# A change to a kernel

A Trainium2 kernel in raw Bass. Each change is traced through the code before it is run; then its result is given, and at the end why.

## The inputs

From the reference program:

~~~python
D_MODEL = 1024
BATCH = 1
SEQ = 256
DEPTH = 2
CTX_LEN = 256
GRID_W = 64
EPS = 1e-6
A_HEADS = 4
A_QK = 128
A_V = 256
A_WIDTH = A_HEADS * A_V
A_CHUNK = 64
F_BIAS_LO = 3.0
F_BIAS_HI = 6.0
B_HEADS = 8
B_QK = 64
B_V = 128
B_WIDTH = B_HEADS * B_V
B_QBLOCK = 128
ROPE_AXIS_DIM = B_QK // 2
ROPE_THETA = 10000.0
C_GROUPS = 4
C_GROUP_DIM = 256
C_WIDTH = C_GROUPS * C_GROUP_DIM
N_BRANCH = 3
COL_SIZES = (
    A_HEADS * A_QK, A_HEADS * A_QK, A_WIDTH, 4 * A_HEADS, A_WIDTH, A_WIDTH,
    B_HEADS * 2 * B_QK, B_HEADS * 2 * B_QK, B_WIDTH, B_WIDTH,
    C_WIDTH, C_WIDTH,
    N_BRANCH * D_MODEL,
)
D_IN = 2 * A_HEADS * A_QK + 3 * A_WIDTH + 4 * A_HEADS + 4 * B_HEADS * B_QK + 2 * B_WIDTH + 2 * C_WIDTH + N_BRANCH * D_MODEL
HEAD_DIM = 64
MEM_LEN = 256
Q_BLOCK = 128
NEG = -1e30
A_HEADS_2 = 8
A_KV_HEADS = 2
B_KV_HEADS = 2
B_WINDOW = 128
C_HEADS = 8
C_Q_RANK = 256
C_KV_RANK = 128
C_NOPE = 64
C_ROPE = 32
C_V = 64
D_HEADS = 8
D_WIN_R = 8
D_WIN_C = 16
X_HEADS = 4
def setup_inputs(seed=0):
    out = dict(first_inputs(seed))
    for name, value in second_inputs(seed + 1).items():
        if name != "x":
            out[name + "_2"] = value
    return out
def setup_inputs(seed=0):
    import zlib
    import numpy as np
    out = dict(_drawn_inputs(seed))
    spreads = {}
    factors = {'norm_w': 7.103,
     'a_norm_w': 8.0,
     'q_norm_w': 8.0,
     'k_norm_w': 8.0,
     'lambda_q1': 6.69,
     'lambda_k1': 5.162,
     'lambda_q2': 5.05,
     'lambda_k2': 6.487,
     'subln_w': 8.0,
     'g_mix_2': 3.146,
     'g_qa_2': 8.0,
     'g_ka_2': 8.0,
     'sink_b_2': 64.0,
     'g_cq_2': 8.0,
     'g_ckv_2': 8.0,
     'rpb_d_2': 4.803,
     'g_xq_2': 7.324,
     'g_mem_2': 4.435,
     'g_ffn_2': 3.16}
    for name, (base, spread) in spreads.items():
        noise = np.random.default_rng([zlib.crc32(name.encode()), seed]).standard_normal(out[name].shape)
        drawn = base * np.exp(spread * noise) if base else spread * noise
        out[name] = jnp.asarray(drawn.astype(out[name].dtype))
    for name, factor in factors.items():
        out[name] = (out[name] * factor).astype(out[name].dtype)
    return out
~~~

## The kernel

This version passes the check below. Parts that the changes do not touch are left out, as marked.

~~~python
import math
from contextlib import ExitStack
import numpy as np
import concourse.bass as bass
from concourse import mybir
F32 = mybir.dt.float32
F32R = mybir.dt.float32r
I32 = mybir.dt.int32
ALU = mybir.AluOpType
ACT = mybir.ActivationFunctionType
AX = mybir.AxisListType.X
EPS = 1e-6
# ... lines 13 to 22 left out
    def add(tag, parts, k0=0, kn=8, kind="conv"):
# ... lines 24 to 158 left out
def program(nc, wpk, xin, memt, vec, tabs, tabs2, rpb, out):
    units = plan_units()
    place, seen_tags = {}, {}
    for u, (tag, kind, *_) in enumerate(units):
# ... lines 163 to 169 left out
    words = [kn * sum(len(p[2]) for p in parts) for _, _, _, kn, parts in units]
    ctx = ExitStack()
    with ctx:
# ... lines 173 to 176 left out
        PS = ctx.enter_context(nc.psum_tensor("PS", [128, 8, 512], F32))
# ... lines 178 to 203 left out
        dve_step = signal("dve_step")
# ... lines 205 to 215 left out
        ident, o1024, o64, o128, o256, one = (tab(n) for n in (128, 1, 2, 1, 4, 4))
# ... lines 217 to 221 left out
        rope2d, rope1d, ropec, winm = (tab(512).rearrange("p (t c) -> p t c", t=2) for _ in range(4))
# ... lines 223 to 232 left out
        def bank(b):
            return PS[:, b]
# ... lines 235 to 274 left out
        Y2, _, GA, GB = (hy(2048 * i, 8, 256) for i in range(4))
# ... lines 276 to 383 left out
        csq, ksq = tm(1024, [2, 256]), tm(768, [1, 256])
        QD, KD, VD, QC, KC, VC_ = tm(7168, [4, 256]), tm(8192, [4, 256]), tm(9216, [2, 512]), tm(2560, [8, 256]), tm(5120, [8, 256]), tm(0, [2, 8, 64])
        def g_of(j):
            return tm(5120 + 512 * (j % 4), [2, 256])
        def gu_bank(j):
            return (j + 2) % 4
        def x_keys(l, h):
            return xk[:, h] if l == 0 else X[:, h, 0:256]
        def x_values(l, h, kb):
            return xv[:, kb, 128 * h:128 * h + 128] if l == 0 else X[:, 4 + 2 * kb + h // 2, 128 * (h % 2):128 * (h % 2) + 128]
        def s_bank(stage, h):
            return (2, 3, 6, 7)[h % 4]
        def y_bank(stage, h):
            if stage[0] == "x":
                return bank(h % 2)
            return bank(h // 2 % 2)
        def outputs_of(stage, p):
            return (2 * p, 2 * p + 1) if stage[0] == "x" else (p,)
        def last_head(stage, i):
            return i if stage[0] == "x" else 2 * i + 1
        y_sb, den_sb = tm(1024, [2, 256]), wtab[:].rearrange("p (a q) -> p a q", a=2)
        def head_rc(h, qt):
            return colS[:, 8 * (h % 4) + 6 + qt:8 * (h % 4) + 7 + qt]
        def stage_of(l):
            return (("ab", "cd")[l], 0)
        def tensor_program(P):
            free = {}
            def mm(o, l, r, start=True, stop=True):
                return P.x.matmul(o, l, r, start=start, stop=stop)
# ... lines 413 to 418 stand in the diff
                return mm(o, ll, rh, False, stop)
            def weights(u):
                P.wait_ge(lo_split, u)
                return unit_view(wh[:, slot(u)], u), unit_view(wl[:, slot(u)], u)
            def proj_t(o, u, c0, m, hl, ready, k0, kn, t0, n, *events, start=True, stop=True):
                w, v = weights(u)
                for k in range(kn):
                    if ready:
                        P.wait_ge(*ready(k0 + k))
                    t = mm3(o, w[:, k, c0:c0 + m], v[:, k, c0:c0 + m], hl[0][:, k0 + k, t0:t0 + n],
                            hl[1][:, k0 + k, t0:t0 + n], start and k == 0, stop and k == kn - 1)
                t.then_inc(*projected.mark(*events))
            def proj_k(o, u, hl, ready, kn, tt0, *events):
                w, v = weights(u)
                for k in range(kn):
                    if ready:
                        P.wait_ge(*ready(k))
                    t = mm3(o, hl[0][:, k, tt0:tt0 + 128], hl[1][:, k, tt0:tt0 + 128], w[:, k, 0:256], v[:, k, 0:256],
                            k == 0, k == kn - 1)
                t.then_inc(*projected.mark(*events))
            def sums(b, sqs, n, ocol, g, at_, *events):
                for i in range(n // 128):
                    for k, sq in enumerate(sqs):
                        t = mm(bank(b)[:, at_ + g * i:at_ + g * i + g], sq[:, 128 * i:128 * i + 128], ocol,
                               k == 0, k == len(sqs) - 1)
                t.then_inc(*pe_step.mark(*events))
            def spread(b, y, n, g, at_, *events):
                m = 128 // g
                for i in range(n // 128):
                    c = y[:, at_ + g * i:at_ + g * i + g]
                    for q in range(g):
                        t = mm(bank(b)[m * q:m * q + m, 128 * i:128 * i + 128], c[:, q:q + 1].to_broadcast([128, m]), ident)
                t.then_inc(*pe_step.mark(*events))
            def ada_unit(q):
# ... lines 453 to 466 left out
                for k in range(8):
                    j = 32 * (k % 4)
                    t = mm(bank(ada_bank(q))[j:j + 32, 0:256], scv[:, k], w[:, k, 0:256], k < 4, k >= 4)
                t.then_inc(*pe_step.mark(("ada_row", q), ("unit", u)))
            def ada_turn(q):
# ... lines 472 to 478 left out
                for h in range(2):
                    t = mm(bank(3 if q < 8 else 6)[:, 2 * h:2 * h + 2], rows[:, 256 * (q % 2) + 128 * h:256 * (q % 2) + 128 * h + 128], sel)
                t.then_inc(*pe_step.mark(("ada_turned", q)))
            def lam(l):
# ... lines 483 to 485 left out
                mm(bank(6)[:, 0:2], one[0:64, 0:1].to_broadcast([64, 128]), small[0:64, 0:2]).then_inc(*pe_step.mark(("lam", l)))
            def rstd_sums(l):
# ... lines 488 to 491 left out
                else:
                    for k in (0, 7):
                        if k:
                            P.wait_ge(act_step, ("square", 1, 7))
                        for i in range(4):
                            t = mm(bank(2 + i)[:, 0:1], squares[1][k][:, 128 * i:128 * i + 128], o1024[:, 0:1], k == 0, k == 7)
# ... lines 498 to 502 left out
                u = place["mem_k", j]
                w, v = unit_view(wh[:, slot(u)], u), unit_view(wl[:, slot(u)], u)
                for c in range(2):
                    for k in range(8):
                        P.wait_ge(dve_step, ("head_low", k))
                        P.wait_ge(lo_split, (u, 0) if k < cut_of(u) // 256 else u)
                        t = mm3(bank(j)[:, 256 * c:256 * c + 256], w[:, k, 128 * c:128 * c + 128], v[:, k, 128 * c:128 * c + 128],
                                MEM_HL[0][:, k], MEM_HL[1][:, k], k == 0, k == 7)
                    t.then_inc(*projected.mark(("mem_k", j), *([("unit", u)] if c else [])))
            def head_sums():
                P.wait_ge(act_step, ("mem_square", 7))
                P.wait_ge(dve_step, ("mem_squared", 6))
                sums(4, [mem_sqs[0], mem_sqs[7]], 256, o1024[:, 0:1], 1, 0, "mem_sums")
            def head_spread():
                P.wait_ge(dve_step, "mem_root")
                spread(4, colS[:, 60:62], 256, 1, 0, "mem_spread")
            def head_values(j):
                u = place["mem_v", j]
                P.wait_ge(dve_step, ("mem_k", j))
                for i in range(2):
                    proj_k(bank(j)[:, 256 * i:256 * i + 256], u, MEM_HL, None, 8, 128 * i, ("mem_v", j), *([("unit", u)] if i else []))
            def branch_a(l):
                t0, N = lay(l)
                i0 = t0 // 128
                ready = h_ready(l)
                def chunk(o, u, c0, k, a, n, *events):
                    w, v = weights(u)
                    P.wait_ge(*ready(k))
                    t = mm3(o, w[:, k, c0:c0 + 128], v[:, k, c0:c0 + 128], H[0][:, k, a:a + n], H[1][:, k, a:a + n], k == 0, k == 7)
                    if k == 7:
# ... lines 533 to 538 stand in the diff
                        if k == lag and l == 0:
                            P.wait_ge(act_step, ("mem_v", 1))
                        if k >= lag:
                            chunk(bank(0)[:, 0:N], uq, 0, k - lag, t0, N, ("a_q", l, 0))
                            chunk(bank(1), uq, 128, k - lag, 0, 512, ("a_k", l, 0), ("unit", uq))
                def qk_unit(h):
                    u = place["a_qk", 4 * l + h]
                    P.wait_ge(dve_step, ("a_z", l, h - 1, 0))
                    proj_t(bank(0)[:, 0:N], u, 0, 128, H, ready, 0, 8, t0, N, ("a_q", l, h))
                    P.wait_ge(dve_step, ("a_z", l, h - 1, 1))
                    proj_t(bank(1), u, 128, 128, H, ready, 0, 8, 0, 512, ("a_k", l, h), ("unit", u))
                def v_half(h, b):
                    u = place["a_v", 4 * l + h]
                    P.wait_ge(act_step, (("a_q", "a_k")[b], l, h))
                    for i in range(2):
                        proj_k(bank(b)[:, 256 * i:256 * i + 256], u, H, ready, 8, 128 * (2 * b + i), ("a_v", l, h, b),
                               *([("unit", u)] if b else []))
# ... lines 556 to 561 stand in the diff
                for d in range(2):
                    for j in range(4):
                        for q, src in enumerate((a_c[d], a_m[d])):
                            t = P.x.transpose(bank(7 - d)[:, 16 * q + 4 * j:16 * q + 4 * j + 4], src[:, 128 * j:128 * j + 128],
                                              ident[dirs[d], dirs[d]])
                t.then_inc(*pe_step.mark(("a_cols", l)))
                def o_gate(h):
                    u = place["a_o", 4 * l + h]
                    for c in range(2):
                        P.wait_ge(act_step, ("a_v", l, h, c))
                        proj_t(bank(c)[:, 0:N], u, 128 * c, 128, H, ready, 0, 8, t0, N, ("a_o", l, h, c), *([("unit", u)] if c else []))
                o_gate(0)
                for h in range(4):
                    if h:
                        P.wait_ge(dve_step, ("a_h", l, h - 1, 3))
                    for d in range(2):
                        t = mm(bank(2 + d)[:, t0:512], ident[dirs[d], 32 * d + h:32 * d + h + 1].to_broadcast([4, 128]), a_r[d][:, t0:512])
                    t.then_inc(*pe_step.mark(("a_pick", l, h)))
                    P.wait_ge(act_step, ("a_k", l, h))
                    if h:
                        P.wait_ge(dve_step, ("a_y", l, h - 1, 1))
                    else:
                        P.wait_ge(act_step, ("a_cm", l))
                    for j in range(4):
                        lo = a_lo(j, t0)
                        mm(bank(4 + j)[:, lo:512], a_qk[:, 1, 128 * j:128 * j + 128], a_qk[:, 0, lo:512]).then_inc(
                            *pe_step.mark(("a_s", l, h, j)))
                    if h:
                        o_gate(h)
                    u = place["a_z", 4 * l + h]
# ... lines 592 to 597 left out
                    for i in range(i0, 4):
                        if i - i0 == 3:
                            P.wait_ge(dve_step, ("a_h", l, h, i0))
                        for d in range(2):
                            js = a_keys[d][i]
                            for j in js:
                                t = mm(a_banks(l, i)[:, d, 0:257], a_dirs[d][:, j, 128 * i:128 * i + 128], a_v[:, j], j == js[0], j == js[-1])
# ... lines 605 to 664 left out
            def merge_b(l):
                t0, N = lay(l)
                base = B_BASE[l]
                def modulation(j):
                    if (q := ada_at(l, "b", j)) is not None:
                        ada_unit(q)
                        ada_turn(q - 1)
                def value(u, j, ks):
                    w, v = weights(u)
                    c = 128 * (j % 2)
                    if ks[0] == 0:
                        P.wait_ge(dve_step, ("m_value", l, "b", j - 2)) if j >= 2 else P.wait_ge(act_step, ("b_exp", l, *B_ALL[l][-1]))
                    for k in ks:
                        P.wait_ge(dve_step, ("YB", l, "b", k))
                        t = mm3(bank(2 + j % 2)[:, 0:N], w[:, k, c:c + 128], v[:, k, c:c + 128], YB[0][:, k, t0:512], YB[1][:, k, t0:512],
                                k == 0, k == 7)
                    if ks[-1] == 7:
                        t.then_inc(*projected.mark(("m_value", l, "b", j), *([("unit", u)] if c else [])))
                for j in range(8):
                    u = place["m_b", 8 * l + j // 2]
                    slot_b(l, base + j)
                    if j >= 2:
                        P.wait_ge(act_step, ("m_gate", l, "b", j - 2))
                    elif l == 0:
                        P.wait_ge(dve_step, ("b_z", l, 3, j))
                    else:
                        P.wait_ge(*((dve_step, ("b_z", l, 3, 1)) if j == 0 else (act_step, ("b_v", l, 3, 1))))
                    proj_t(bank(j % 2)[:, 0:N], u, 128 * (j % 2), 128, H, h_ready(l), 0, 8, t0, N, ("m_gate", l, "b", j),
                           *([("unit", u)] if j % 2 else []))
                    if j % 2:
                        modulation(j // 2)
                u = place["m_b", 8 * l + 4]
# ... lines 697 to 703 stand in the diff
                for j in range(2, 8):
                    u = place["m_b", 8 * l + 4 + j // 2]
                    value(u, j, range(8))
                    if j % 2:
                        modulation(4 + j // 2)
            def slot_b(l, n):
                t0, N = lay(l)
                if pg := B_OUT[l].get(n):
                    P.wait_ge(dve_step, ("b_yo", l, *pg))
                    P.wait_ge(*free[6])
                    for i in range(4):
                        t = turned(bank(6)[:, 128 * i:128 * i + 128], b_yt[b_group(l, *pg) % 2][:, i])
                    t.then_inc(*pe_step.mark(("b_yt", l, *pg)))
                    free[6] = dve_step, b_out(l, *pg)[1][0]
                if pj := B_SCORES[l].get(n):
                    a, t_, nk = b_tile(l, pj[1])
                    P.wait_ge(act_step, ("b_qk", l, pj[0], a))
                    if before := b_prev(l, *pj):
                        P.wait_ge(act_step, ("b_exp", l, *before))
                    else:
                        P.wait_ge(dve_step, ("m_value", l, "a", 7))
                    for m in range(2):
                        t = mm(bank(2 + m)[:, 0:nk], b_qt[a][64 * m:64 * m + 64, 0, 128 * t_:128 * t_ + 128],
                               b_qt[a][64 * m:64 * m + 64, 1, 0:nk])
                    t.then_inc(*pe_step.mark(("b_s", l, *pj)))
                if pj := B_TURNS[l].get(n):
                    a, t_, nk = b_tile(l, pj[1])
                    P.wait_ge(dve_step, ("b_w", l, *pj))
                    if before := b_prev(l, *pj):
# ... lines 733 to 736 left out
                if pj := B_VALUES[l].get(n):
# ... lines 738 to 743 left out
                    for kb in range(nk // 128):
                        t = mm(bank(5)[:, 128 * i:128 * i + 128], b_wt[pj[1] % 2][:, 128 * kb:128 * kb + 128], b_v[pj[0] % 2][:, kb, a],
                               kb == 0, kb == nk // 128 - 1)
                    t.then_inc(*pe_step.mark(("b_pv", l, *pj)))
            def branch_b(l):
# ... lines 749 to 754 left out
                if l == 0:
                    for t_ in range(2):
                        for c, cols in enumerate((ident, perm1)):
                            mm(bank(6)[:, 128 * c + 64 * t_:128 * c + 64 * t_ + 64], rope1[0:64, c, 128 * t_:128 * t_ + 128],
                               by_half(cols[0:64, 0:64]))
                for c in range(2):
                    t = mm(bank(6)[:, 256 + 64 * c:320 + 64 * c], vcol(("qnw", "knw")[c] + str(l))[0:64].to_broadcast([64, 128]),
                           by_half(ident[0:64, 0:64]))
# ... lines 763 to 798 left out
            def branch_c(l):
# ... lines 800 to 803 left out
                def output(g):
                    P.wait_ge(act_step, ("c_uc", l, g, 0))
                    P.wait_ge(dve_step, ("c_uc", l, g, 1))
                    for kc in range(2):
# ... lines 808 to 810 left out
                        for s in seqs:
                            for a, z, col in ((0, 129, 0), (129, 256, 256)):
                                for c in range(2):
                                    t = mm(bank(6 + kc)[:, 256 * s + a:256 * s + z], CS[:, c, col + 128 * kc:col + 128 * kc + 128],
                                           c_uc[:, c, s, a:z], c == 0, c == 1)
                        t.then_inc(*pe_step.mark(("c_f2", l, g, kc)))
                for g in range(4):
# ... lines 818 to 825 left out
                        if c in seqs:
                            P.wait_ge(act_step, ("c_u", l, g, c))
                        elif g == 0:
                            P.wait_ge(act_step, ("m_gate", l, "b", 6))
                        else:
                            P.wait_ge(act_step, ("c_z", l, g - 1, 0))
                        proj_t(bank(c)[:, 0:N], u, 128 * c, 128, H, ready, 0, 8, t0, N, ("c_z", l, g, c), *([("unit", u)] if c else []))
                    if g:
                        output(g - 1)
                    P.wait_ge(act_step, ("c_u", l, g, 1))
                    for c in range(2):
                        if g:
                            P.wait_ge(dve_step if c else act_step, ("c_uc", l, g - 1, c))
                        else:
                            P.wait_ge(dve_step, ("m_value", l, "b", 6 + c))
                        for s in seqs:
                            for t_ in range(2):
                                t = mm(bank(2 + c)[:, 256 * s:256 * s + 256], c_u[:, 2 * s + t_, 128 * c:128 * c + 128], CS[:, t_, 512:768],
                                       t_ == 0, t_ == 1)
                        t.then_inc(*pe_step.mark(("c_f1", l, g, c)))
                return output
            def project_out(l):
                t0, N = lay(l)
                for j in range(4):
                    u = place["w_out", 4 * l + j]
                    for h in range(2):
                        P.wait_ge(dve_step, ("X", l, 2 * j + h - 2)) if j else P.wait_ge(act_step, ("m_gate", l, "c", 6 + h))
                        proj_t(bank(h)[:, 0:N], u, 128 * h, 128, H, lambda k: (dve_step, ("merged", l, k)), 0, 8, t0, N,
                               ("w_out", l, 2 * j + h), *([("unit", u)] if h else []))
# ... lines 855 to 861 stand in the diff
                P.wait_ge(dve_step, ("squared", name, 6))
                if name == "gmix0":
                    P.wait_ge(dve_step, ("mem", 7))
                sums(6, [sqs[0], sqs[7]], 256, o1024[:, 0:1], 1, 0, (name, "sums"))
            def norm_spread(name):
                P.wait_ge(dve_step, (name, "root"))
                spread(6, inv, 256, 1, 0, (name, "spread"))
            def normed(name):
                return lambda k: (dve_step, (name, k))
            def mem(k):
                return dve_step, ("mem_low", k)
            def two(u, b, hl, ready, event):
                for c in range(2):
                    proj_t(bank(b)[:, 256 * c:256 * c + 256], u, 128 * c, 128, hl, ready, 0, 8, 0, 256, event, *([("unit", u)] if c else []))
            def twok(u, b, hl, ready, event):
                for i in range(2):
                    proj_k(bank(b)[:, 256 * i:256 * i + 256], u, hl, ready, 8, 128 * i, event, *([("unit", u)] if i else []))
            def resid(stage, tag, n_units, kn, cols, first_free):
                l = stage[1]
                for j in range(n_units):
                    u = place[tag, j + (n_units * l if tag == "x_o" else 0)]
                    for i in range(cols // 256):
                        b = i % 2 if cols > 256 else j % 2
                        x = (cols // 256) * j + i
                        P.wait_ge(*first_free(b)) if x < 2 else P.wait_ge(dve_step, (stage, "x", x - 2))
                        for c in range(2):
                            proj_t(bank(b)[:, 256 * c:256 * c + 256], u, 256 * i + 128 * c, 128, Y2, lambda k: (dve_step, (stage, "y", k)),
                                   0, kn, 0, 256, (stage, "x", x), *([("unit", u)] if c and i == cols // 256 - 1 else []))
            def heads(stage, n_heads, qf, kf, vf, ofun, first_s, first_t, ofree, need, between=None):
                def scores(s):
                    for h in (2 * s, 2 * s + 1):
                        need(h)
                        P.wait_ge(*freed(stage, h - 4)) if s >= 2 else first_s(h)
                    for qt in range(2):
                        for h in (2 * s, 2 * s + 1):
                            t = mm(v2(s_bank(stage, h))[:, qt], qf(h, qt), kf(h))
                            if qt:
                                t.then_inc(*pe_step.mark((stage, "s", h)))
                def denominators(p):
                    for h in (2 * p, 2 * p + 1):
                        P.wait_ge(dve_step, (stage, "rc", h))
                        ofree(h)
                    for qt in range(2):
                        for h in (2 * p, 2 * p + 1):
                            m = ofun(h).shape[0]
                            o = 0 if m == 128 else 64 * (h % 2)
                            t = mm(y_bank(stage, h)[o:o + m, 256 + 128 * qt:384 + 128 * qt], head_rc(h, qt).to_broadcast([128, m]), ident)
                            if qt:
                                t.then_inc(*pe_step.mark((stage, "den", h)))
                scores(0)
# ... lines 912 to 917 stand in the diff
                        denominators(s - 2)
                        for h in (2 * s - 4, 2 * s - 3):
                            P.wait_ge(act_step, (stage, "wt", h))
                        for kb in range(2):
                            for h in (2 * s - 4, 2 * s - 3):
                                t = mm(ofun(h), vf(h, kb), SMT[:, h % 2, kb], kb == 0, kb == 1)
                                if kb:
                                    t.then_inc(*pe_step.mark((stage, "pv", h)))
                    if 1 <= s <= n_heads // 2:
                        for h in (2 * s - 2, 2 * s - 1):
                            P.wait_ge(act_step, (stage, "exp", h))
                            P.wait_ge(act_step, (stage, "wt", h - 2)) if s >= 2 else first_t(h)
                            for kb in range(2):
                                for qt in range(2):
                                    t = turned(bank(4 + h % 2)[:, 256 * kb + 128 * qt:256 * kb + 128 * qt + 128],
                                               SM[h % 4][:, qt, 128 * kb:128 * kb + 128])
                            t.then_inc(*pe_step.mark((stage, "wt", h)))
            def memory(i, half, b):
                tag, j = ("x_k", "x_v")[i // 2], i % 2
                u = place[tag, j]
                if tag == "x_k":
                    proj_t(bank(b)[:, 256 * half:256 * half + 256], u, 128 * half, 128, M2, mem, 0, 8, 0, 256, (tag, 0, j),
                           *([("unit", u)] if half else []))
                else:
                    proj_k(bank(b)[:, 256 * half:256 * half + 256], u, M2, mem, 8, 128 * half, (tag, 0, j),
                           *([("unit", u)] if half else []))
            def rope(key, src, n, perm, m, b, after):
                P.wait_ge(*after)
                for i in range(n):
                    t = mm(bank(b)[0:m, 256 * i:256 * i + 256], perm[0:m, 0:m], src[0:m, i])
                t.then_inc(*pe_step.mark((key, "rot")))
            def self_attention():
                hm = normed("gmix0")
                P.wait_ge(consts_in, "second")
                u = place["ab_k", 0]
                P.wait_ge(act_step, ("x_k", 0, 0))
                two(u, 0, GA, hm, "ab_k")
                u = place["ab_v", 0]
                P.wait_ge(act_step, ("x_k", 0, 1))
                twok(u, 1, GA, hm, "ab_v")
                P.wait_ge(act_step, "ab_ksq")
                P.wait_ge(act_step, ("rs", "gmix0"))
                sums(6, [sqk], 256, b_ocol, 2, 0, "ab_k0_sums")
                for i in range(4):
                    kind, j = divmod(i, 2)
                    u = place["ab_q", i]
                    if i >= 2:
                        P.wait_ge(dve_step, ("ab_q", i - 2))
                    elif i == 0:
                        P.wait_ge(dve_step, "ab_k")
                    else:
                        P.wait_ge(act_step, "ab_v")
                    for c in range(2):
# ... lines 971 to 982 stand in the diff
                            P.wait_ge(act_step, ("ab_qsq", 1))
                            P.wait_ge(dve_step, ("ab_q_norm", 0))
                            sums(6, [tm(512, [512])], 512, b_ocol, 2, 0, ("ab_q_sums", 1))
                    if i == 1:
                        P.wait_ge(act_step, ("ab_qsq", 0))
                        sums(6, [tm(0, [512])], 512, b_ocol, 2, 0, ("ab_q_sums", 0))
                    if i == 2:
                        rope("ab_q0", tm(2560, [2, 256]), 2, perm2, 128, 4, (dve_step, ("ab_q_norm", 0)))
                P.wait_ge(dve_step, ("ab_q_root", 1))
                spread(6, colS[:, 40:48], 512, 2, 0, ("ab_q_spread", 1))
                for half in range(2):
                    memory(2, half, 2)
                P.wait_ge(dve_step, "ab_k0_rope")
                rope("ab_q1", tm(3072, [2, 256]), 2, perm2, 128, 7, (dve_step, ("ab_q_norm", 1)))
                P.wait_ge(dve_step, "ab_k1_rope")
                rope("ab_q2", tm(3584, [2, 256]), 2, perm2, 128, 5, (dve_step, ("ab_q", 2)))
                P.wait_ge(dve_step, "ab_q0_rope")
                rope("ab_q3", tm(4096, [2, 256]), 2, perm2, 128, 4, (dve_step, ("ab_q", 3)))
                for half in range(2):
                    memory(3, half, 3)
                def qf(h, qt):
                    p, o = h % 8, 64 * (h % 2)
                    return (Q, QB)[h // 8][o:o + 64, p // 2, 128 * qt:128 * qt + 128]
                def kf(h):
                    return K[64 * (h % 2):64 * (h % 2) + 64, h // 8]
                def vf(h, kb):
                    o = 128 * (h // 8) + 64 * (h % 2)
                    return VV[:, kb, o:o + 64]
                def ofun(h):
                    return y_bank(("ab", 0), h)[64 * (h % 2):64 * (h % 2) + 64, 0:256]
                def ofree(h):
                    P.wait_ge(dve_step, (("ab", 0), "o", h // 2 - 2) if h >= 4 else ("ab_q", 3))
                def need(h):
                    P.wait_ge(dve_step, "ab_q1_rope" if h < 8 else "ab_q3_rope")
                    P.wait_ge(act_step, "ab_v")
                heads(("ab", 0), 16, qf, kf, vf, ofun,
                      lambda h: P.wait_ge(*((act_step, ("x_v", 0, h)) if h < 2 else (dve_step, ("ab_q", 3)))),
                      lambda h: P.wait_ge(dve_step, ("ab_q3_rope", "ab_q2_rope")[h]), ofree, need)
                resid(("ab", 0), "ab_out", 4, 8, 256, lambda b: (dve_step, (("ab", 0), "o", 6 + b)))
            def latent_attention():
# ... lines 1023 to 1033 stand in the diff
                for k in range(8):
                    for n_, (a_, b_) in enumerate(((w, GB[0]), (w, GB[1]), (v, GB[0]))):
                        t = mm(bank(0)[0:32, 0:256], a_[:, k, 128:160], b_[:, k, 0:256], k == 0 and n_ == 0, k == 7 and n_ == 2)
                t.then_inc(*projected.mark("kr", ("unit", u)))
                P.wait_ge(act_step, "cq_sq")
                P.wait_ge(act_step, ("rs", "gmix1"))
                sums(6, [csq[:, 0], csq[:, 1]], 256, o256[:, 0:1], 1, 0, "cq_sums")
                for i in range(4):
                    kind, j = divmod(i, 2)
                    u = place[("d_q", "d_k")[kind], j]
                    if i >= 2:
                        P.wait_ge(dve_step, ("d_qk", i - 2))
                    else:
                        P.wait_ge(dve_step, ("kr", "ckv_raw")[j])
                    two(u, j, GB, hm, ("d_qk", i))
                    if i == 0:
                        P.wait_ge(dve_step, "cq_root")
                        spread(6, colS[:, 40:42], 256, 1, 0, "cq_spread")
                    if i == 1:
                        P.wait_ge(dve_step, "kr")
                        mm(bank(7)[64:96, 0:256], permc[64:96, 64:96], kr[64:96, 0]).then_inc(*pe_step.mark("kr_rot"))
                        P.wait_ge(dve_step, "cq_norm")
                        P.wait_ge(act_step, "ckv_sq")
                        sums(6, [ksq[:, 0]], 256, o128[:, 0:1], 1, 0, "ckv_sums")
                    if i == 2:
                        P.wait_ge(dve_step, "ckv_root")
                        spread(6, colS[:, 40:42], 256, 1, 0, "ckv_spread")
                for j in range(2):
                    u = place["d_v", j]
                    P.wait_ge(dve_step, ("d_qk", 2 + j))
                    twok(u, j, GB, hm, ("d_v", j))
                u = place["uq", 0]
                P.wait_ge(dve_step, "cq")
                for h in range(8):
                    b = h // 2 % 2
                    P.wait_ge(act_step, ("qc", h // 2 - 2) if h >= 4 else ("d_v", b))
                    proj_t(bank(b)[0:96, 256 * (h % 2):256 * (h % 2) + 256], u, 96 * h, 96, CQ, None, 0, 2, 0, 256, ("qc", h // 2),
                           *([("unit", u)] if h == 7 else []))
                    if h in (3, 5, 7):
                        i = h // 2 - 1
                        if i == 2:
                            P.wait_ge(dve_step, "qc0_rope")
                        rope(f"qc{i}", QC[:, 2 * i:2 * i + 2], 2, permc, 96, 6 + (i + 0) % 2, (act_step, ("qc", i)))
                u = place["ukv", 0]
                P.wait_ge(dve_step, "ckv")
# ... lines 1079 to 1084 stand in the diff
                    proj_t(bank(b)[0:64, 256 * (h % 2):256 * (h % 2) + 256], u, 128 * h, 64, CKV, None, 0, 1, 0, 256, ("kc", h // 2))
                w, v = weights(u)
                for i in range(2):
                    wv = lambda z: z[:, 0].rearrange("p (h c) -> p h c", c=128)[:, :, 64:128]
                    P.wait_ge(act_step, ("kc", 2 + i))
                    for n_, (a_, b_) in enumerate(((CKV[0], w), (CKV[0], v), (CKV[1], w))):
                        t = mm(bank(i), a_[:, 0, 128 * i:128 * i + 128], wv(b_), n_ == 0, n_ == 2)
                    t.then_inc(*projected.mark(("vc", i), *([("unit", u)] if i else [])))
                def qf(h, qt):
                    o = 64 * (h % 2)
                    return QC[0:96, h, 128 * qt:128 * qt + 128] if h < 8 else QD[o:o + 64, h % 8 // 2, 128 * qt:128 * qt + 128]
                def kf(h):
                    o = 64 * (h % 2)
                    return KC[0:96, h] if h < 8 else KD[o:o + 64, h % 8 // 2]
                def vf(h, kb):
                    return VC_[:, kb, h] if h < 8 else VD[:, kb, 64 * (h % 8):64 * (h % 8) + 64]
                def ofun(h):
                    return y_bank(("cd", 0), h)[64 * (h % 2):64 * (h % 2) + 64, 0:256]
                def ofree(h):
                    P.wait_ge(dve_step, (("cd", 0), "o", h // 2 - 2)) if h >= 4 else P.wait_ge(act_step, ("vc", h // 2))
                def need(h):
                    if h < 8:
                        P.wait_ge(act_step, "kc")
                        P.wait_ge(act_step, ("vc", 1))
                        P.wait_ge(dve_step, "qc3_rope")
                heads(("cd", 0), 16, qf, kf, vf, ofun, lambda h: None, lambda h: None, ofree, need)
                resid(("cd", 0), "cd_out", 4, 8, 256, lambda b: (dve_step, (("cd", 0), "o", 6 + b)))
            def freed(stage, h):
                masked = stage[0] in ("ab", "cd") and h >= 8
                return (dve_step, (stage, "masked", h)) if masked else (act_step, (stage, "exp", h))
            def second_block(l):
# ... lines 1116 to 1122 left out
                        else:
                            norm_spread("gmix0")
                    self_attention()
                else:
                    latent_attention()
                for j in range(2):
                    u = place["x_q", 2 * l + j]
                    P.wait_ge(dve_step, (stage_of(l), "x", 2 + j))
                    two(u, j, GA, normed(f"gxq{l}"), ("xq", l, j))
                    if j == 0:
                        norm_sums(f"gxq{l}")
                def need(h):
                    P.wait_ge(act_step, ("xq", l, 1))
                    if l:
                        P.wait_ge(mem_in, "projected")
                    if h >= 2:
                        P.wait_ge(dve_step, (f"gxq{l}", "root"))
                def ofree(h):
                    if h >= 2:
                        P.wait_ge(dve_step, (("x", l), "o", h - 2))
                heads(("x", l), 4, lambda h, qt: Q[:, h, 128 * qt:128 * qt + 128], lambda h: x_keys(l, h),
                      lambda h, kb: x_values(l, h, kb), lambda h: bank(h % 2)[:, 0:256],
                      lambda h: None, lambda h: None, ofree, need)
                resid(("x", l), "x_o", 2, 4, 512, lambda b: (dve_step, (("x", l), "o", 2 + b)))
                for j in range(22):
                    u = place["gu", 22 * l + j]
                    if j >= 4:
                        P.wait_ge(dve_step, ("gu_in", l, j - 4))
                    elif j < 2:
# ... lines 1152 to 1157 stand in the diff
                    if j == 1:
                        norm_spread(f"gffn{l}")
                for j in range(8):
                    for i in range(2):
                        u = place["dn", 16 * l + 2 * j + i]
                        if i == 0:
                            P.wait_ge(dve_step, ("dn", l, j - 2) if j >= 2 else ("gu_in", l, 18 + j))
                        proj_t(bank(j % 2)[:, 0:256], u, 0, 128, MID, lambda k: (pool_step, ("mid", l, k)), 11 * i, 11, 0, 256,
                               ("dn", l, j, i), ("unit", u), start=i == 0, stop=i == 1)
            P.wait_ge(consts_in, "first")
            P.wait_ge(pool_step, "constants")
# ... lines 1169 to 1174 stand in the diff
            rstd_sums(0)
            head_spread()
# ... lines 1177 to 1183 stand in the diff
                    ada_turn(q - 1)
                if q == 1:
                    rstd_spread(0)
            ada_turn(NADA - 1)
            head_values(1)
            for l in range(2):
                branch_a(l)
                merge(l, "a", lambda h: outputs_turned(l, h))
                branch_b(l)
                merge_b(l)
                merge(l, "c", branch_c(l))
                project_out(l)
            for l in range(2):
                second_block(l)
            norm_sums("gfin")
            norm_spread("gfin")
        def scalar_program(A):
            def act(o, i, f, *events, **kw):
                return A.x.activation(o, i, f, **kw).then_inc(*act_step.mark(*events))
            def convert(u):
                if u is None:
                    return
                n, c, s, r = words[u], cut_of(u), slot(u), ring_slot(u)
                A.wait_ge(raw_in[r], u)
                if (before := unit_before(u)) is not None:
                    A.wait_ge(projected, ("unit", before))
                A.x.activation(wh[:, s, 0:c], raw[:, r, 0:c], ACT.Copy).then_inc(*hi_split.mark((u, 0)))
                A.x.activation(wh[:, s, c:n], raw[:, r, c:n], ACT.Copy).then_inc(*hi_split.mark((u, 1)))
            def high(u, part):
# ... lines 1213 to 1597 left out
            def self_attention():
# ... lines 1599 to 1615 left out
                heads(("ab", 0), 16, lambda h: h >= 8, lambda h, qt: 0.125,
                      lambda h: (h % 8) // 2 + 4 * (h % 2) if h >= 8 else None, lambda h: None)
                resid_units("ab_out", 0, 4, ("ab", 0), "gxq0")
# ... lines 1619 to 1627 left out
            def latent_attention():
# ... lines 1629 to 1663 left out
                heads(("cd", 0), 16, lambda h: h >= 8, lambda h, qt: 96.0 ** -0.5 if h < 8 else 0.125, lambda h: None, None)
                resid_units("cd_out", 0, 4, ("cd", 0), "gxq1")
# ... lines 1666 to 1745 left out
        def vector_program(D):
# ... lines 1747 to 2296 left out
            def self_attention():
# ... lines 2298 to 2340 left out
                heads(("ab", 0), 16, lambda h: 0.125, lambda h: winm if h >= 8 else None,
                      lambda h: (h % 8) // 2 + 4 * (h % 2) if h >= 8 else None)
                resid(("ab", 0), "ab_out", 0, 4, 256, "gxq0")
            def latent_attention():
# ... lines 2345 to 2398 left out
                heads(("cd", 0), 16, lambda h: 96.0 ** -0.5 if h < 8 else 0.125,
                      lambda h: BB[:, :, h % 8].rearrange("p q r k -> p q (r k)") if h >= 8 else None, lambda h: None)
                resid(("cd", 0), "cd_out", 0, 4, 256, "gxq1")
            def second_block(l):
# ... lines 2403 to 2428 left out
                def scaled(j):
# ... lines 2430 to 2433 left out
                    tt(g_of(j), v2(gu_bank(j)), rs2x2, ALU.mult, ("gu_in", l, j))
# ... lines 2435 to 2464 left out
            D.x.reduce_sum(sel, ident.rearrange("p (j c) -> p c j", j=4)[:, 0:2], AX).then_inc(*dve_step.mark("sel"))
# ... lines 2466 to 2621 left out
        def sync_program(S):
# ... lines 2623 to 2651 left out
            S.x.dma_start(ident, tabs[:, 0:128]).then_inc(*consts_in.mark("first", by=16))
# ... lines 2653 to 2695 left out
        for _ in range(2):
# ... lines 2697 to 2704 left out
        def _(e):
            sync_program(Lane(e, True))
        @block.tensor
        def _(e):
            tensor_program(Lane(e, True))
        @block.scalar
        def _(e):
            scalar_program(Lane(e, True))
        @block.vector
        def _(e):
            vector_program(Lane(e, True))
        @block.gpsimd
        def _(e):
# ... lines 2718 to 2839 left out
~~~

## The check

Each version is built for the chip and then run in the instruction-level simulator with its race detector on. The run must end, and the outputs must be finite and agree with the reference within bounds. A version can fail by a data race, a semaphore race, a deadlock, NaN or inf, wrong values, a read of memory that it has not written, or a refusal by the build. The simulator fills memory that was never written with NaN and refuses most reads of bytes that still belong to an earlier tile.

## Change 1, to the kernel above

~~~diff
--- before.py
+++ after.py
@@ -413,6 +413,9 @@
             def turned(o, i):
                 p = i.shape[0]
                 return P.x.transpose(o, i, ident[0:p, 0:p])
+            def keep(n, o):
+                for _ in range(n):
+                    mm(o, ident, ident)
             def mm3(o, lh, ll, rh, rl, start, stop):
                 mm(o, lh, rh, start, False)
                 mm(o, lh, rl, False, False)
@@ -533,6 +536,8 @@
                         t.then_inc(*projected.mark(*events))
                 def first_units(lag):
                     ug, uq = place["gate", l], place["a_qk", 4 * l]
+                    if l:
+                        keep(10, bank(7)[:, 0:128])
                     for k in range(8 + lag):
                         if k < 8:
                             chunk(bank(2), ug, 0, k, 0, 512, ("gate", l), ("unit", ug))
@@ -556,6 +561,8 @@
                 if l:
                     P.wait_ge(dve_step, ("X", 0, 7))
                 first_units(2 if l else 8)
+                if l:
+                    keep(14, bank(7)[:, 0:128])
                 for b in range(2):
                     v_half(0, b)
                 P.wait_ge(dve_step, ("a_rc", l))
@@ -697,7 +704,11 @@
                 for j in range(2):
                     slot_b(l, base + 8 + j)
                     value(u, j, range(7 - l))
+                if l:
+                    keep(10, bank(7)[:, 0:128])
                 slot_b(l, base + 10)
+                if l:
+                    keep(5, bank(7)[:, 0:128])
                 for j in range(2):
                     value(u, j, range(7 - l, 8))
                 modulation(4)
@@ -855,7 +866,9 @@
                     if l == 0 and j == 0:
                         ada_turn(23)
                 if l == 0:
+                    keep(6, bank(7)[:, 0:128])
                     rstd_sums(1)
+                    keep(6, bank(7)[:, 0:128])
                     rstd_spread(1)
             def norm_sums(name):
                 P.wait_ge(act_step, ("square", name, 7))
@@ -912,6 +925,8 @@
                 for s in range(n_heads // 2 + 2):
                     if between:
                         between(s)
+                    if s == 1:
+                        keep({"ab": 17, "cd": 7, "x": 6}[stage[0]], bank(4 if stage[0] == "x" else 0)[:, 0:128])
                     if s + 1 < n_heads // 2:
                         scores(s + 1)
                     if s >= 2:
@@ -971,12 +986,14 @@
                         proj_t(bank(j)[:, 256 * c:256 * c + 256], u, 128 * c, 128, GA, hm, 0, 8, 0, 256, ("ab_q", i),
                                *([("unit", u)] if c else []))
                         if c == 0 and i == 0:
+                            keep(10, bank(6)[:, 256:384])
                             P.wait_ge(dve_step, "ab_k0_root")
                             spread(6, colS[:, 40:44], 256, 2, 0, "ab_k0_spread")
                         if c == 0 and i == 1:
                             rope("ab_k0", kraw[:, 0:1], 1, perm2, 128, 7, (dve_step, "ab_k0_norm"))
                             rope("ab_k1", kraw[:, 1:2], 1, perm2, 128, 5, (dve_step, "ab_k"))
                         if c == 0 and i == 2:
+                            keep(7, bank(6)[:, 256:384])
                             P.wait_ge(dve_step, ("ab_q_root", 0))
                             spread(6, colS[:, 40:48], 512, 2, 0, ("ab_q_spread", 0))
                         if c == 0 and i == 3:
@@ -1023,11 +1040,13 @@
                 hm = normed("gmix1")
                 u = place["cq", 0]
                 P.wait_ge(dve_step, ("dn", 0, 6))
+                keep(3, bank(0)[:, 0:128])
                 two(u, 0, GB, hm, "cq")
                 norm_sums("gmix1")
                 u = place["ckv", 0]
                 P.wait_ge(dve_step, ("dn", 0, 7))
                 proj_t(bank(1)[:, 0:256], u, 0, 128, GB, hm, 0, 8, 0, 256, "ckv")
+                keep(7, bank(6)[:, 256:384])
                 norm_spread("gmix1")
                 P.wait_ge(dve_step, "cq_raw")
                 w, v = weights(u)
@@ -1079,6 +1098,7 @@
                 for h in range(8):
                     if h == 2:
                         P.wait_ge(dve_step, "qc1_rope")
+                        keep(5, bank(7)[:, 0:128])
                         rope("qc3", QC[:, 6:8], 2, permc, 96, 7, (act_step, ("qc", 3)))
                     b = h // 2 % 2
                     P.wait_ge(act_step, ("kc", h // 2 - 2) if h >= 4 else ("qc", 2 + b))
@@ -1152,6 +1172,8 @@
                         P.wait_ge(act_step, (("x", l), "exp", j))
                     else:
                         P.wait_ge(dve_step, (("x", l), "x", j))
+                    if j == 0:
+                        keep(4, bank(gu_bank(0))[:, 0:128])
                     two(u, gu_bank(j), GB, normed(f"gffn{l}"), ("gu", l, j))
                     if j == 0:
                         norm_sums(f"gffn{l}")
@@ -1169,6 +1191,7 @@
             P.wait_ge(dve_step, "halves")
             lam(0)
             lam(1)
+            keep(18, bank(7)[:, 0:128])
             head_keys(0)
             head_sums()
             head_keys(1)
@@ -1177,7 +1200,9 @@
             ada_unit(0)
             for q in range(1, NADA):
                 if q == 6:
+                    keep(6, bank(2)[:, 0:128])
                     ada_turn(5)
+                    keep(9, bank(2)[:, 0:128])
                     head_values(0)
                 ada_unit(q)
                 if q != 6:
~~~

### Trace

1. Hunks in order.
- `keep(n, o)`: n matmuls `mm(o, ident, ident)`, default `start=True, stop=True`, no wait, no increment.
- `first_units`, l=1: 10 into bank 7 cols 0:128; 14 more after it.
- `merge_b`, l=1: 10 and 5 into bank 7 around `slot_b(l, base + 10)`.
- `project_out`, l=0: 6 and 6 into bank 7 around `rstd_sums(1)`.
- `heads`, s==1: 17/7 into bank 0 (ab/cd), 6 into bank 4 (x).
- `self_attention`: 10 (i=0) and 7 (i=2) into bank 6 cols 256:384.
- `latent_attention`: 3 into bank 0; 7 into bank 6 cols 256:384; 5 into bank 7 before the `qc3` rope.
- `second_block`: 4 into `gu_bank(0)` = bank 2.
- Start: 18 into bank 7; 6 and 9 into bank 2 at q==6.

2. Operand legality. `ident` is a 128-column table, already the moving operand in `spread` and, sliced and broadcast, the stationary one in `a_pick`. The output is [128,128] in one bank, 512 bytes per partition. `P.wait_ge(consts_in, "first")` precedes the first keep, and `ident` is loaded under "first". Semaphore counts do not move, since no keep increments. This closes for every site.

3. What must hold at each site? A keep overwrites 128 columns on all four quadrants, and its start flag clears the written-bits of the whole bank. The Trainium skill's PSUM page says that TensorE writing while VectorE or ScalarE reads the same bank and quadrant is a collision even at disjoint columns, so safety goes by bank. Each site therefore needs three things: no live data in those columns, no open group in the bank, and no unordered reader of the bank.

4. `heads`, ab. The s==1 keep writes bank 0. Its last writer is `ab_q` i=2 (j=0). Before `heads`, `rope("ab_q2", ...)` waits `(dve_step, ("ab_q", 2))`. `scores(1)`, issued at s=0, waits `("ab_q", 3)` through `first_s(h)` for h=2,3. The first `pv` into bank 0 comes at s=2 and starts afresh. Nothing live is hit.

5. `heads`, cd. Bank 0 last holds `("vc", 0)`. `need(0)` in `scores(0)` waits `(act_step, ("vc", 1))`, the later of the two drains on the in-order ScalarE counter. Closed there.

6. `heads`, x. Bank 4 last held `wt` transposes of the ab/cd stage. The `pv` loop waits `(act_step, (stage, "wt", h))` for every head, up to h=14 and 15. The s==1 turn of h=0 then writes bank 4 in PE order. No reader remains.

7. `gu_bank(0)` = 2. For j=0 the keep follows `P.wait_ge(act_step, (("x", l), "exp", j))` or its sibling; those branch conditions are partly omitted. Bank 2 is `s_bank` of h=0, whose exp is earlier than the `wt` waits already made. Closed either way.

8. Latent bank 0 and bank 7. `keep(3, bank(0)...)` follows `("dn", 0, 6)`; dn j=6 uses bank 6 % 2 = 0, so it is drained. `keep(5, bank(7)...)` follows `"qc1_rope"`; i=1 rotates into bank 6 + 1 = 7, and that wait says its reader has finished. Both stand behind the proper wait.

9. Layer bank-7 sites. In `project_out(0)` the last printed user is `c_f2` with kc=1. The projection waits `("merged", l, k)` for all k, which by the dataflow follows the c outputs. The bank of `rstd_spread` is left out, as are those of `ada_bank` and the turns in `slot_b`, so those parts cannot be decided on the page. In `merge_b` the open value groups sit in banks 2 and 3, so bank 7 clears none of their bits. The 18 at the start come after the two `lam` calls, which use bank 6.

10. Bank 2 at q==6: `ada_turn` for q<8 uses bank 3 and `head_values` uses banks 0 and 1. `ada_bank(5)` and `rstd_sums(0)` are omitted, so this stays open without a finding.

11. Bank 6 in `latent_attention`. By hand: `norm_sums("gmix1")` runs `sums(6, ..., 256, o1024[:, 0:1], 1, 0, ...)`, writing bank 6 cols 0 and 1 and marking `("gmix1", "sums")`. Another engine then reads those two columns to form the root that `norm_spread` waits for with `P.wait_ge(dve_step, (name, "root"))`. PE goes on: wait `("dn", 0, 7)`, project ckv into bank 1, then `keep(7, bank(6)[:, 256:384])`, and only then `norm_spread`.

Is there a wait between the sums and the keep that covers the reader? `("dn", 0, 7)` produces the last X block, which the squares need before the sums exist, so it precedes the reader. `hm(k)` was already waited for by `two(..., "cq")`. `weights(u)` waits on `lo_split`, a weight split and not the root. The only wait naming the reader's result is inside `norm_spread`, after the keep. So seven PE writes to bank 6, all quadrants, are unordered with a read of bank 6 cols 0:2.

12. Do disjoint columns save it? The sum data survive, since columns 0:2 are not written and the flag clears bits only. By bytes there is no overlap; by bank there is. Step 3 makes the bank the unit, and a collision needs no shared byte.

13. The same shape in `self_attention`, i=0: `sums(6, [sqk], ..., "ab_k0_sums")` writes cols 0:4, then the c=0 projection waits `"ab_k"` to free bank 0, then keep(10) into bank 6 precedes `P.wait_ge(dve_step, "ab_k0_root")`. The order of `"ab_k"` against the root read in the vector program is omitted.

For i=2: `("ab_q_sums", 0)` is issued at i=1 after the c loop, the projection waits `("ab_q", 0)`, and keep(7) comes before `("ab_q_root", 0)`. Again the closing wait stands below the keep.

14. Weighing. Values should stay right at the decided sites, and no wait cycle arises, because keeps neither wait nor signal. The printed fault is the bank 6 group, clearest at `gmix1`: a PE write and another engine's read of one bank with nothing between them. It is met whatever the timing if the race check counts banks; it escapes only if that check compares bytes. The omitted bank choices of steps 9 and 10 add a smaller risk of the same kind. The forecast is a data race by PSUM bank conflict.

Verdict before the run: it fails with a data race (chance of passing: 35 in 100).

### Result

The version failed with a data race.

~~~text
PsumBankConflict: PSUM bank conflict (core 0): DVE READ(PS) and the earlier PE WRITE(PS) both use PSUM bank 6, partitions 0-31, and nothing orders them: the earlier instruction is PE instruction #10083 and engine DVE is only synchronized with PE instructions through #10050.
Prior Instruction I-11434 :  PE Matmult out=[dt.float32@PS_set+3328:[[4096, 128], [1, 128]]] in=[dt.float32@T_set:[[2572, 128], [1, 128]], dt.float32@T_set:[[2572, 128], [1, 128]]] start_tensor_calc=True stop_tensor_calc=True tile_size=(128, 128) tile_position=(0, 0) 
Current Instruction I-23549 : DVE TensorTensor wait:S[dve_step]>=1442 out=[dt.float32@small_set+48:[[64, 128], [1, 4]]] in=[dt.float32@PS_set+3072:[[4096, 128], [1, 4]], dt.float32@small_set+16:[[64, 128], [1, 4]]] op=AluOpType.add  update:S[dve_step]++1
~~~

## Trying a fix

Step 13 found it: PE's write at 3328 is keep(10), bank 6 column 256; DVE's four columns from 3072 are "ab_k0_sums". The i=2 and gmix1 keeps share the slip. Bank j between its projection halves, and drained bank 7, need no new wait.

~~~diff
--- before.py
+++ after.py
@@ -987,5 +987,5 @@
                                *([("unit", u)] if c else []))
                         if c == 0 and i == 0:
-                            keep(10, bank(6)[:, 256:384])
+                            keep(10, bank(j)[:, 256:384])
                             P.wait_ge(dve_step, "ab_k0_root")
                             spread(6, colS[:, 40:44], 256, 2, 0, "ab_k0_spread")
@@ -994,5 +994,5 @@
                             rope("ab_k1", kraw[:, 1:2], 1, perm2, 128, 5, (dve_step, "ab_k"))
                         if c == 0 and i == 2:
-                            keep(7, bank(6)[:, 256:384])
+                            keep(7, bank(j)[:, 256:384])
                             P.wait_ge(dve_step, ("ab_q_root", 0))
                             spread(6, colS[:, 40:48], 512, 2, 0, ("ab_q_spread", 0))
@@ -1047,5 +1047,5 @@
                 P.wait_ge(dve_step, ("dn", 0, 7))
                 proj_t(bank(1)[:, 0:256], u, 0, 128, GB, hm, 0, 8, 0, 256, "ckv")
-                keep(7, bank(6)[:, 256:384])
+                keep(7, bank(7)[:, 0:128])
                 norm_spread("gmix1")
                 P.wait_ge(dve_step, "cq_raw")
~~~

In self_attention the c=1 projection already writes columns 256:512 of bank j unguarded after c=0, so no reader can sit between the halves, and it restarts what the keeps leave. At gmix1, bank 7 last held the x scores of h=3, whose exp PE awaited before its transposes; kr_rot comes later. No count changes. The remaining risk is a later keep the first fault hid, though the heads, gu and qc3 sites follow printed waits. Chance of passing: 88 in 100.

The patched version passed the check.

The run confirms that all three moved keeps pass together; none was tested alone, and the patched version was not run on a chip. The patch cures the fault and gives up no keep, overlap or wait. "unguarded after c=0" is false: `P.wait_ge(dve_step, "ab_k0_root")` or its `("ab_q_root", 0)` sibling stands before c=1, so that no reader sits between the halves rests on the left-out `mark`.

## Why change 1 failed

The rule that bank and quadrant count, not columns, comes from the message and the Trainium skill's PSUM page. Before the change, PE's next write to bank 6 after each of these sums was a `spread`, behind its wait for the root. A chip would be harmed when the two overlap: the page gives `PSUM_COLLISION`, status 1004 and wrong read data.

The trace in hindsight. The forecast was right. Step 3 set the deciding rule, and step 13 named the reported pair.

Step 14's "clearest at `gmix1`" is not refuted, since that site has the same shape, but it is not the pair reported: those sums are two columns wide, the message's read is four, and `self_attention` is issued first. Step 7 is false in "those branch conditions are partly omitted": `elif j < 2:` and the waits under it are printed.

Step 13 left the order of `"ab_k"` against the root read to unprinted vector code; the message settles that nothing orders the read and the keep. It also settles step 14's doubt whether the check counts banks. The two sites besides it were not run alone; the patched version has moved one to bank j and the other to bank 7. Steps 9 and 10 rested on omitted banks; the patched version passes with those keeps where the change put them.

To carry over. When filler matmuls are added to keep the tensor engine busy, check that every earlier ScalarE or VectorE read or write of the target bank, in a quadrant that the filler writes, is ordered before the filler, even when the columns are disjoint. A wait that stands just below the filler does not cover it.
